# A change to a kernel

A Trainium2 kernel in Tile. Each change is traced through the code before it is run; then its result is given, and at the end why.

## The inputs

From the reference program:

~~~python
D_MODEL = 1024
BATCH = 1
SEQ = 512
DEPTH = 1
CHUNK = 64
CONV_WIDTH = D_MODEL // 2
CONV_GROUPS = 8
CONV_K = 3
ATTN_HEADS = 8
HEAD_DIM = 64
ATTN_WIDTH = ATTN_HEADS * HEAD_DIM
N_BRANCH = 2
Q_BLOCK = 128
FFN_HIDDEN = 2816
FFN_CONV_K = 3
EPS = 1e-6
IN_SPLITS = (CONV_WIDTH, CONV_WIDTH, CONV_WIDTH, ATTN_WIDTH, ATTN_WIDTH, ATTN_WIDTH, ATTN_HEADS, N_BRANCH * D_MODEL)
IN_WIDTH = sum(IN_SPLITS)
kernel_name = "hybrid_gated_conv_fox_convffn"
_drawn_inputs = setup_inputs
def setup_inputs(seed: int = 0) -> dict:
    key = jax.random.key(seed)
    ks = jax.random.split(key, 16)
    f32 = jnp.float32
    L = DEPTH
    x = jax.random.normal(ks[0], (BATCH, SEQ, D_MODEL), f32)
    norm_mix_g = 1.0 + 0.02 * jax.random.normal(ks[1], (L, D_MODEL), f32)
    w_in = jax.random.normal(ks[2], (L, D_MODEL, IN_WIDTH), f32) * D_MODEL ** -0.5
    b_f = 2.0 + 0.5 * jax.random.normal(ks[3], (L, ATTN_HEADS), f32)
    b_gate = 0.02 * jax.random.normal(ks[4], (L, N_BRANCH * D_MODEL), f32)
    conv_mix_w = jax.random.normal(ks[5], (L, CONV_K, CONV_WIDTH), f32) * CONV_K ** -0.5
    w_out_conv = jax.random.normal(ks[6], (L, CONV_WIDTH, D_MODEL), f32) * CONV_WIDTH ** -0.5
    w_out_attn = jax.random.normal(ks[7], (L, ATTN_WIDTH, D_MODEL), f32) * ATTN_WIDTH ** -0.5
    w_o = jax.random.normal(ks[8], (L, D_MODEL, D_MODEL), f32) * D_MODEL ** -0.5
    norm_ffn_g = 1.0 + 0.02 * jax.random.normal(ks[9], (L, D_MODEL), f32)
    w_up = jax.random.normal(ks[10], (L, D_MODEL, 2 * FFN_HIDDEN), f32) * D_MODEL ** -0.5
    conv_ffn_w = jax.random.normal(ks[11], (L, FFN_CONV_K, 2 * FFN_HIDDEN), f32) * FFN_CONV_K ** -0.5
    w_down = jax.random.normal(ks[12], (L, FFN_HIDDEN, D_MODEL), f32) * FFN_HIDDEN ** -0.5
    norm_f_g = 1.0 + 0.02 * jax.random.normal(ks[13], (D_MODEL,), f32)
    return {"x": x, "norm_mix_g": norm_mix_g, "w_in": w_in, "b_f": b_f, "b_gate": b_gate,
            "conv_mix_w": conv_mix_w, "w_out_conv": w_out_conv, "w_out_attn": w_out_attn,
            "w_o": w_o, "norm_ffn_g": norm_ffn_g, "w_up": w_up, "conv_ffn_w": conv_ffn_w,
            "w_down": w_down, "norm_f_g": norm_f_g}
def setup_inputs(seed=0):
    import zlib
    import numpy as np
    out = dict(_drawn_inputs(seed))
    spreads = {}
    factors = {'norm_mix_g': 2.673, 'b_gate': 8.0, 'norm_ffn_g': 11.562, 'norm_f_g': 7.506}
    for name, (base, spread) in spreads.items():
        noise = np.random.default_rng([zlib.crc32(name.encode()), seed]).standard_normal(out[name].shape)
        drawn = base * np.exp(spread * noise) if base else spread * noise
        out[name] = __import__('jax').numpy.asarray(drawn.astype(out[name].dtype))
    for name, factor in factors.items():
        out[name] = (out[name] * factor).astype(out[name].dtype)
    return out
~~~

## The kernel

This version passes the check below.

~~~python
from contextlib import ExitStack
import concourse.bass as bass
import concourse.tile as tile
from concourse import mybir
from concourse.masks import make_identity
from concourse._compat import with_exitstack
F32 = mybir.dt.float32
F32R = mybir.dt.float32r
AF = mybir.ActivationFunctionType
ALU = mybir.AluOpType
P = 128
D = 1024
S = 512
KB = D // P
NT = S // P
H = 8
HD = 64
CW = 512
FFN = 2816
NP = FFN // P
EPS = 1e-6
PIN = True
NWARM = 10
NPP = 4
NCT = 5
POOL_OUT = (1, 3, 5)
BIG = 1e30
G1, G2, GF, BG, CM, CF, BF = 0, 8, 16, 24, 40, 52, 184
ME, MO = 185, 186
NV = 187
VW = 4 * HD + H
WC = 2 * (S + H)
@with_exitstack
def block_kernel(ctx, tc, xT, vecs, wv, win, wmix, wo, wup, wdn, outT):
    nc = tc.nc
    PSUM = bass.MemoryType.PSUM
    cp = ctx.enter_context(tc.tile_pool(name="cp", bufs=1))
    wp = ctx.enter_context(tc.tile_pool(name="wp", bufs=2))
    ps = ctx.enter_context(tc.tile_pool(name="ps", bufs=1, space=PSUM))
    def keep(ins):
        return tc.keep_in_program_order(ins) if PIN else ins
    def bank(i, name):
        return ps.tile([P, S], F32, tag=f"b{i}", name=name)
    def ring(*ids):
        st = [0]
        def f(name):
            st[0] += 1
            return bank(ids[(st[0] - 1) % len(ids)], name)
        return f
    vec = cp.tile([P, NV], F32, tag="vec", name="vec")
    nc.gpsimd.dma_start(vec, vecs)
    def col(i):
        return vec[:, i : i + 1]
    ident = cp.tile([P, P], F32, tag="ident", name="ident")
    make_identity(nc, ident)
    ones = cp.tile([P, P], F32, tag="ones", name="ones")
    nc.vector.memset(ones, 1.0)
    strip = cp.tile([P, S], F32, tag="strip", name="strip")
    nc.gpsimd.memset(strip, 0.0)
    nc.gpsimd.affine_select(
        out=strip[:, 3 * P :],
        in_=strip[:, 3 * P :],
        compare_op=ALU.is_ge,
        fill=BIG,
        base=0,
        pattern=[[-1, P]],
        channel_multiplier=1,
    )
    tbl = cp.tile([P, 1], F32, tag="tbl", name="tbl")
    nc.scalar.activation(tbl, ones[:, :1], AF.Exp)
    warm = bank(7, "warm")
    for i in range(NWARM):
        keep(nc.tensor.matmul(warm[:, :P], ones, ones, start=True, stop=True))
    def chunk(src, name, ncol=D, dve=False):
        raw = wp.tile([P, WC], F32, tag="raw", name=f"raw_{name}", bufs=3)[:, :ncol]
        nc.sync.dma_start(raw, src)
        hi = wp.tile([P, WC], F32R, tag="whi", name=f"whi_{name}", bufs=2)[:, :ncol]
        lo = wp.tile([P, WC], F32R, tag="wlo", name=f"wlo_{name}", bufs=2)[:, :ncol]
        if dve:
            nc.vector.tensor_copy(hi, raw)
        else:
            nc.scalar.activation(hi, raw, AF.Copy)
        nc.vector.tensor_sub(lo, raw, hi.bitcast(F32))
        return hi, lo
    def mm3(out, wh, wl, xh, xl, start, stop):
        keep(nc.tensor.matmul(out, wh, xh, start=start, stop=False))
        keep(nc.tensor.matmul(out, wl, xh, start=False, stop=False))
        keep(nc.tensor.matmul(out, wh, xl, start=False, stop=stop))
    ex = cp.tile([P, NT], F32, tag="ex", name="ex")
    nc.gpsimd.memset(ex, -0.5)
    def rstd_col(sums, n, bc, name):
        pc = bank(bc, f"pc_{name}")
        for i, sq in enumerate(sums):
            for t in range(n):
                keep(nc.tensor.matmul(
                    pc[:, t : t + 1], sq[:, t * P : (t + 1) * P], ones[:, 0:1],
                    start=i == 0 and t == 0, stop=i == len(sums) - 1 and t == n - 1,
                ))
        ms = cp.tile([P, NT], F32, tag="ms", name=f"ms_{name}", bufs=2)
        nc.vector.tensor_scalar(ms[:, :n], pc[:, :n], 1.0 / D, EPS, op0=ALU.mult, op1=ALU.add)
        rc = cp.tile([P, NT], F32, tag="rc", name=f"rc_{name}", bufs=2)
        nc.gpsimd.tensor_tensor(rc[:, :n], ms[:, :n], ex[:, :n], op=ALU.pow)
        dg = cp.tile([P, NT, P], F32, tag="dg", name=f"dg_{name}")
        for t in range(n):
            nc.vector.tensor_scalar_mul(dg[:, t, :], ident, rc[:, t : t + 1])
        return rc, dg
    def rstd_bc(dg, n, bb, name):
        pb = bank(bb, f"pb_{name}")
        keep(nc.tensor.matmul(
            pb[:, : n * P], ones, dg.rearrange("p a b -> p (a b)")[:, : n * P], start=True, stop=True
        ))
        return pb
    def rstd_sb(pb, name):
        rb = cp.tile([P, S], F32, tag="rb", name=f"rb_{name}")
        nc.scalar.activation(rb, pb, AF.Copy)
        return rb
    ab = ExitStack()
    abp = ab.enter_context(tc.tile_pool(name="abp", bufs=1))
    xgh = abp.tile([P, KB, S], F32R, tag="xgh", name="xgh")
    xgl = abp.tile([P, KB, S], F32R, tag="xgl", name="xgl")
    oth = abp.tile([P, 4, S], F32R, tag="oth", name="oth")
    otl = abp.tile([P, 4, S], F32R, tag="otl", name="otl")
    ych = abp.tile([P, 4, S], F32R, tag="ych", name="ych")
    ycl = abp.tile([P, 4, S], F32R, tag="ycl", name="ycl")
    at = ExitStack()
    ap = at.enter_context(tc.tile_pool(name="ap", bufs=1, side="right"))
    def ct(name):
        return ap.tile([P, S], F32, tag="ct", name=name, bufs=NCT)
    vh = ap.tile([P, NT, 4, 3, HD], F32R, tag="vh", name="vh")
    vl = ap.tile([P, NT, 4, 3, HD], F32R, tag="vl", name="vl")
    for t in (vh, vl):
        nc.gpsimd.memset(t.bitcast(F32)[:, :, :, 1, :], 0.0)
    ssq = cp.tile([P, S], F32, tag="ssq", name="ssq1")
    pa = [bank(t, f"pa{t}") for t in range(NT)]
    pb_ = [bank(4 + t, f"pb{t}") for t in range(NT // 2)]
    pb = [pb_[t // 2][:, (t % 2) * 4 * HD : (t % 2 + 1) * 4 * HD] for t in range(NT)]
    xs2 = None
    for kb in range(KB):
        if kb % 2 == 0:
            xs2 = ap.tile([P, 2, S], F32, tag="qt" if kb < 4 else "ka", name=f"xs{kb}", bufs=2)
        xs = xs2[:, kb % 2, :]
        nc.sync.dma_start(xs, xT[:, kb, :])
        wh, wl = chunk(wv[kb], f"v{kb}", S + H, kb == 0)
        nc.scalar.activation(xgh[:, kb, :], xs, AF.Copy, scale=col(G1 + kb))
        nc.vector.scalar_tensor_tensor(
            xgl[:, kb, :], xs, col(G1 + kb), xgh.bitcast(F32)[:, kb, :], op0=ALU.mult, op1=ALU.subtract
        )
        if kb == 0:
            nc.scalar.activation(ssq, xs, AF.Square)
        else:
            sq = ap.tile([P, S], F32, tag="pp", name=f"sq{kb}", bufs=NPP)
            nc.scalar.activation(sq, xs, AF.Square)
            nc.gpsimd.tensor_add(ssq, ssq, sq)
        for t in range(NT):
            ts = slice(t * P, (t + 1) * P)
            xh, xl = xgh[:, kb, ts], xgl[:, kb, ts]
            mm3(pa[t][:, :VW], xh, xl, wh[:, :VW], wl[:, :VW], kb == 0, kb == KB - 1)
            mm3(pb[t], xh, xl, wh[:, VW:], wl[:, VW:], kb == 0 and t % 2 == 0, kb == KB - 1 and t % 2 == 1)
            if (kb, t) == (KB - 1, 0):
                rc1, dg1 = rstd_col([ssq], NT, 6, "n1")
    def proj(idx, name, evac, bank):
        st = {}
        def half(i):
            if i == 0:
                st["w"] = chunk(win[idx], name)
                st["p"] = bank(f"p_{name}")
            wh, wl = st["w"]
            for kb in range(4 * i, 4 * i + 4):
                ks = slice(kb * P, (kb + 1) * P)
                mm3(st["p"], wh[:, ks], wl[:, ks], xgh[:, kb, :], xgl[:, kb, :], kb == 0, kb == KB - 1)
            if i == 1:
                evac(st["p"])
        return [lambda: half(0), lambda: half(1)]
    QB = [ap.tile([P, 2, S], F32R, tag=f"qb{i}", name=f"qb{i}") for i in range(2)]
    KBt = [ap.tile([P, 2, S], F32R, tag=f"kb{i}", name=f"kb{i}") for i in range(2)]
    for t in (*QB, *KBt):
        nc.gpsimd.memset(t.bitcast(F32)[HD : HD + 4, :, :], 1.0)
    QT, KA = {}, {}
    def mv(dst, src):
        nc.sync.dma_start(dst.bitcast(F32), src.bitcast(F32))
    def put_f(dst, f0):
        mv(dst, fr[f0 : f0 + H + 1 : H, :])
    def evac_qk(pr, isq, late=None):
        def f(p):
            nm = f"{'q' if isq else 'k'}{pr}"
            t = ct(f"t_{nm}")
            if isq:
                nc.vector.scalar_tensor_tensor(t, p, -(HD ** -0.5), rb1, op0=ALU.mult, op1=ALU.mult)
            else:
                nc.vector.tensor_mul(t, p, rb1)
            hi = ap.tile([P, S], F32R, tag="qkh", name=f"h_{nm}", bufs=1)
            lo = ap.tile([P, S], F32R, tag="qkl", name=f"l_{nm}", bufs=1)
            nc.scalar.activation(hi, t, AF.Copy)
            nc.vector.tensor_sub(lo, t, hi.bitcast(F32))
            a = ap.tile([P, 2, S], F32R, tag="qt" if isq else "ka", name=f"a_{nm}", bufs=2)
            b = (QB if isq else KBt)[pr % 2]
            (QT if isq else KA)[pr] = a
            for e in range(2):
                hs = slice(e * HD, (e + 1) * HD)
                mv(a[:HD, e, :], hi[hs, :])
                mv(a[HD:, e, :], (lo if isq else hi)[hs, :])
                mv(b[:HD, e, :], (hi if isq else lo)[hs, :])
                h = 2 * pr + e
                f0 = h + (2 * H if isq else 0)
                r = HD + (0 if isq else 2)
                aux = (b[r : r + 2, e, :], f0)
                if late is None:
                    put_f(*aux)
                else:
                    late.append(aux)
        return f
    def taps(u, z, w):
        nc.scalar.activation(u, z, AF.Copy, scale=col(w + 2))
        nc.vector.scalar_tensor_tensor(
            u[:, 1:], z[:, : S - 1], col(w + 1), u[:, 1:], op0=ALU.mult, op1=ALU.add
        )
        nc.vector.scalar_tensor_tensor(
            u[:, 2:], z[:, : S - 2], col(w), u[:, 2:], op0=ALU.mult, op1=ALU.add
        )
    cst = {}
    def evac_cc(i):
        def f(p):
            cst[i] = ct(f"cc{i}")
            nc.vector.tensor_mul(cst[i], p, rb1)
        return f
    def evac_cin(i):
        def f(p):
            z, u = ct(f"z{i}"), ct(f"u{i}")
            nc.vector.tensor_mul(z, p, rb1)
            nc.gpsimd.tensor_mul(z, z, cst[i])
            taps(u, z, CM + 3 * i)
            cst[i] = u
        return f
    def evac_cb(i):
        def f(p):
            y = ct(f"y{i}")
            nc.vector.tensor_mul(y, p, rb1)
            nc.gpsimd.tensor_mul(y, y, cst[i])
            nc.scalar.activation(ych[:, i, :], y, AF.Copy)
            nc.vector.tensor_sub(ycl[:, i, :], y, ych.bitcast(F32)[:, i, :])
        return f
    PT, PA = {}, {}
    def scores(pr, e, qb):
        n = (qb + 1) * P
        nn = max(n, 256)
        qs = slice(qb * P, (qb + 1) * P)
        s = bank_s(f"s{pr}{e}{qb}")
        keep(nc.tensor.matmul(s[:, :nn], QT[pr][:, e, qs], KA[pr][:, e, :nn], start=True, stop=False))
        keep(nc.tensor.matmul(
            s[:, :nn], QB[pr % 2][: HD + 4, e, qs], KBt[pr % 2][: HD + 4, e, :nn], start=False, stop=True
        ))
        m = ap.tile([P, 4], F32, tag="m", name=f"m{pr}{e}{qb}", bufs=6)
        nc.vector.tensor_tensor_reduce(
            s[:, :n], s[:, :n], strip[:, S - n :], 1.0, 3.0e38, ALU.add, ALU.min, m[:, 0:1]
        )
        pt = ap.tile([P, S], F32, tag="pp", name=f"pp{pr}{e}{qb}", bufs=NPP)
        nc.scalar.activation(
            pt[:, :n], s[:, :n], AF.Exp, scale=-1.0, bias=m[:, 0:1], accum_out=m[:, 1:2]
        )
        nc.vector.reciprocal(m[:, 2:3], m[:, 1:2])
        nc.gpsimd.tensor_scalar(pt[:, :n], pt[:, :n], m[:, 2:3], 0.0, op0=ALU.mult, op1=ALU.add)
        PA[pr, e, qb] = pt
    def transp(pr, e, qb):
        n = (qb + 1) * P
        half, r = qb // 2, qb % 2
        if r == 0:
            PT[pr, e, half] = [
                ap.tile([P, 2 * half + 2, 2 * P], F32R, tag=f"pt{x}{half}", name=f"pt{x}{pr}{e}{half}", bufs=2) for x in "hl"
            ]
        th, tl = PT[pr, e, half]
        pt = PA.pop((pr, e, qb))
        tp = bank_t(f"tp{pr}{e}{qb}")
        for kb in range(qb + 1):
            ks = slice(kb * P, (kb + 1) * P)
            keep(nc.tensor.transpose(tp[:, ks], pt[:, ks], ident))
        rs = slice(r * P, (r + 1) * P)
        src = tp[:, :n].rearrange("p (a b) -> p a b", b=P)
        nc.scalar.activation(th[:, : qb + 1, rs], src, AF.Copy)
        nc.vector.tensor_sub(tl[:, : qb + 1, rs], src, th.bitcast(F32)[:, : qb + 1, rs])
    def attend(pr, half):
        o = bank(7, f"o{pr}{half}")
        nk = 2 * half + 2
        for e in range(2):
            th, tl = PT.pop((pr, e, half))
            for kb in range(nk):
                cs = slice(P, 2 * P) if kb == nk - 1 else slice(0, 2 * P)
                wh = vh[:, kb, pr, e : e + 2, :].rearrange("p a b -> p (a b)")
                wl = vl[:, kb, pr, e : e + 2, :].rearrange("p a b -> p (a b)")
                mm3(
                    o[:, cs], wh, wl, th[:, kb, cs], tl[:, kb, cs],
                    e == 0 and kb == 0, e == 1 and kb == nk - 1,
                )
        hs = slice(half * 2 * P, (half + 1) * 2 * P)
        nc.scalar.activation(oth[:, pr, hs], o[:, : 2 * P], AF.Copy)
        nc.vector.tensor_sub(otl[:, pr, hs], o[:, : 2 * P], oth.bitcast(F32)[:, pr, hs])
    def run_all(fs):
        for f in fs:
            f()
    fr = ap.tile([4 * H, S], F32R, tag="fr", name="fr")
    zn = ap.tile([P, NT, 4, H], F32, tag="zn", name="zn")
    for t in range(NT):
        src = pa[t][:, 4 * HD : VW].unsqueeze(1).to_broadcast([P, 4, H])
        nc.vector.tensor_scalar_mul(zn[:, t], src, rc1[:, t : t + 1])
    def forget():
        n = 4 * H
        bf, me, mo = vec[:n, BF : BF + 1], vec[:n, ME : ME + 1], vec[:n, MO : MO + 1]
        z, e, o = ct("fz")[:n, :], ct("fe")[:n, :], ct("fo")[:n, :]
        nc.scalar.activation(e, pz[:n, :], AF.Abs, bias=bf)
        nc.scalar.activation(e, e, AF.Exp, scale=-1.0)
        nc.scalar.activation(e, e, AF.Ln, bias=1.0)
        nc.vector.tensor_scalar(z, pz[:n, :], bf, 0.0, op0=ALU.add, op1=ALU.min)
        nc.vector.tensor_sub(z, z, e)
        nc.gpsimd.memset(o, 1.0)
        nc.vector.tensor_tensor_scan(e, o, z, 0.0, op0=ALU.mult, op1=ALU.add)
        hi = ap.tile([n, S], F32R, tag="ct", name="fh", bufs=NCT)
        nc.scalar.activation(hi, e, AF.Copy)
        nc.vector.tensor_sub(e, e, hi.bitcast(F32))
        nc.vector.tensor_scalar_mul(e, e, mo)
        nc.vector.scalar_tensor_tensor(fr, hi.bitcast(F32), me, e, op0=ALU.mult, op1=ALU.add)
    for t in range(NT):
        for g, (p, w) in enumerate(((pa[t], 4 * HD), (pb[t], 4 * HD))):
            src = p[:, :w].rearrange("p (a b c) -> p a b c", a=2, b=2)
            for e in range(2):
                pr = slice(2 * g, 2 * g + 2)
                nc.scalar.activation(vh[:, t, pr, 2 * e, :], src[:, :, e, :], AF.Copy, scale=rc1[:, t : t + 1])
                nc.vector.scalar_tensor_tensor(
                    vl[:, t, pr, 2 * e, :], src[:, :, e, :], rc1[:, t : t + 1],
                    vh.bitcast(F32)[:, t, pr, 2 * e, :], op0=ALU.mult, op1=ALU.subtract,
                )
    aux0 = []
    f0, f1 = proj(12, "q0", evac_qk(0, True, aux0), ring(7))
    f0()
    rb1 = rstd_sb(rstd_bc(dg1, NT, 6, "n1"), "n1")
    f1()
    run_all(proj(16, "k0", evac_qk(0, False, aux0), ring(6)))
    pz = bank(7, "pz")
    for t in range(NT):
        keep(nc.tensor.transpose(
            pz[: 4 * H, t * P : (t + 1) * P], zn[:, t].rearrange("p a b -> p (a b)"), ident
        ))
    forget()
    for a in aux0:
        put_f(*a)
    run_all(proj(13, "q1", evac_qk(1, True), ring(0)))
    run_all(proj(17, "k1", evac_qk(1, False), ring(1)))
    acc, bank_s, bank_t = ring(0, 1, 2), ring(3, 4), ring(5, 6)
    def conv(i):
        return (
            proj(4 + i, f"cc{i}", evac_cc(i), acc)
            + proj(8 + i, f"cin{i}", evac_cin(i), acc)
            + proj(i, f"cb{i}", evac_cb(i), acc)
        )
    def qk(pr):
        return proj(12 + pr, f"q{pr}", evac_qk(pr, True), acc) + proj(16 + pr, f"k{pr}", evac_qk(pr, False), acc)
    fill = conv(0) + qk(2) + conv(1) + qk(3) + conv(2) + conv(3)
    units = [(pr, e, qb) for pr in range(4) for hf in range(2) for qb in (2 * hf, 2 * hf + 1) for e in range(2)]
    LT, LA = 3, 5
    for i in range(max(len(units) + LA, len(fill))):
        if i < len(units):
            scores(*units[i])
        if i < len(fill):
            fill[i]()
        if 0 <= i - LT < len(units):
            transp(*units[i - LT])
        if 0 <= i - LA < len(units):
            pr, e, qb = units[i - LA]
            if e == 1 and qb % 2 == 1:
                attend(pr, qb // 2)
    at.close()
    acc = ring(*range(8))
    xp = ctx.enter_context(tc.tile_pool(name="xp", bufs=1, side="right"))
    x1 = xp.tile([P, KB, S], F32, tag="x1", name="x1")
    x1h = xp.tile([P, KB, S], F32R, tag="x1h", name="x1h")
    x1l = xp.tile([P, KB, S], F32R, tag="x1l", name="x1l")
    mg = ExitStack()
    mp = mg.enter_context(tc.tile_pool(name="mp", bufs=1))
    mh = mp.tile([P, KB, S], F32R, tag="mh", name="mh")
    ml = mp.tile([P, KB, S], F32R, tag="ml", name="ml")
    def mt(name):
        return mp.tile([P, S], F32, tag="mt", name=name, bufs=6)
    def evac_gate(idx, dst):
        def f(p):
            g = mt(f"g{idx}")
            nc.vector.tensor_mul(g, p, rb1)
            nc.scalar.activation(g, g, AF.Sigmoid, bias=col(BG + idx))
            dst.append(g)
        return f
    for j in range(KB):
        gs = []
        run_all(proj(20 + j, f"ga{j}", evac_gate(j, gs), acc))
        run_all(proj(28 + j, f"gb{j}", evac_gate(8 + j, gs), acc))
        wh, wl = chunk(wmix[j], f"mix{j}")
        yc, ya = acc(f"yc{j}"), acc(f"ya{j}")
        for pp, hh, ll, o in ((yc, ych, ycl, 0), (ya, oth, otl, 4)):
            for k in range(4):
                ks = slice((o + k) * P, (o + k + 1) * P)
                mm3(pp, wh[:, ks], wl[:, ks], hh[:, k, :], ll[:, k, :], k == 0, k == 3)
        a, b = gs
        nc.vector.tensor_mul(a, a, yc)
        nc.vector.tensor_mul(b, b, ya)
        nc.gpsimd.tensor_add(a, a, b)
        nc.scalar.activation(mh[:, j, :], a, AF.Copy)
        nc.vector.tensor_sub(ml[:, j, :], a, mh.bitcast(F32)[:, j, :])
    ssq2 = cp.tile([P, S], F32, tag="ssq", name="ssq2", bufs=1)
    def square_into(ssq, x, first, pool, name):
        if first:
            nc.scalar.activation(ssq, x, AF.Square)
        else:
            sq = pool.tile([P, S], F32, tag="sq", name=name, bufs=2)
            nc.scalar.activation(sq, x, AF.Square)
            nc.gpsimd.tensor_add(ssq, ssq, sq)
    def lead(srcs, names, xh, xl, mid=None, late=None):
        w = [chunk(s, n) for s, n in zip(srcs, names)]
        p = [acc(f"p_{n}") for n in names]
        def part(i, kbs):
            for kb in kbs:
                ks = slice(kb * P, (kb + 1) * P)
                mm3(p[i], w[i][0][:, ks], w[i][1][:, ks], xh[:, kb, :], xl[:, kb, :], kb == 0, kb == KB - 1)
        part(0, range(KB - 1))
        if mid is not None:
            mid()
        part(1, range(4))
        part(0, (KB - 1,))
        part(1, range(4, KB))
        if late is not None:
            late()
        return p
    def block(src, name, xh, xl):
        wh, wl = chunk(src, name)
        q = acc(f"p_{name}")
        for kb in range(KB):
            ks = slice(kb * P, (kb + 1) * P)
            mm3(q, wh[:, ks], wl[:, ks], xh[:, kb, :], xl[:, kb, :], kb == 0, kb == KB - 1)
        return q
    po = None
    for j in range(KB):
        if j == 0:
            po = lead([wo[0], wo[1]], ["wo0", "wo1"], mh, ml)
        p = po[j] if j < 2 else block(wo[j], f"wo{j}", mh, ml)
        xr = mt(f"xr{j}")
        nc.sync.dma_start(xr, xT[:, j, :])
        nc.vector.tensor_add(x1[:, j, :], p, xr)
        nc.scalar.activation(x1h[:, j, :], x1[:, j, :], AF.Copy, scale=col(G2 + j))
        nc.vector.scalar_tensor_tensor(
            x1l[:, j, :], x1[:, j, :], col(G2 + j), x1h.bitcast(F32)[:, j, :],
            op0=ALU.mult, op1=ALU.subtract,
        )
        square_into(ssq2, x1[:, j, :], j == 0, mp, f"sq2_{j}")
    mg.close()
    ab.close()
    fp = ctx.enter_context(tc.tile_pool(name="fp", bufs=1))
    gh = fp.tile([P, NP, S], F32R, tag="gh", name="gh")
    gl = fp.tile([P, NP, S], F32R, tag="gl", name="gl")
    rb2 = None
    for j in range(NP):
        uu = []
        if j == 0:
            nrm = {}
            def mid():
                nrm["c"] = rstd_col([ssq2], NT, 6, "n2")
            def late():
                nrm["b"] = rstd_sb(rstd_bc(nrm["c"][1], NT, 7, "n2"), "n2")
            pu = lead([wup[0], wup[1]], ["up00", "up01"], x1h, x1l, mid, late)
            rb2 = nrm["b"]
        for s_ in range(2):
            p = pu[s_] if j == 0 else block(wup[2 * j + s_], f"up{j}{s_}", x1h, x1l)
            z = fp.tile([P, S], F32, tag="fz", name=f"fz{j}{s_}", bufs=3)
            nc.vector.tensor_mul(z, p, rb2)
            u = fp.tile([P, S], F32, tag="fu", name=f"fu{j}{s_}", bufs=4)
            taps(u, z, CF + 3 * (2 * j + s_))
            uu.append(u)
        a, b = uu
        nc.scalar.activation(a, a, AF.Silu)
        nc.gpsimd.tensor_mul(a, a, b)
        nc.scalar.activation(gh[:, j, :], a, AF.Copy)
        nc.vector.tensor_sub(gl[:, j, :], a, gh.bitcast(F32)[:, j, :])
    ssq3 = cp.tile([P, S], F32, tag="ssq", name="ssq3")
    def down(j, c):
        k0 = 8 * c
        nk = min(8, NP - k0)
        wh, wl = chunk(wdn[j, :, k0 * P : (k0 + nk) * P], f"dn{j}{c}", nk * P)
        def f(p, ts):
            for k in range(nk):
                ks = slice(k * P, (k + 1) * P)
                kb = k0 + k
                mm3(p, wh[:, ks], wl[:, ks], gh[:, kb, ts], gl[:, kb, ts], kb == 0, kb == NP - 1)
        return f
    full = slice(0, S)
    for j in range(KB - 1):
        p = bank(j % 4, f"pd{j}")
        for c in range(3):
            down(j, c)(p, full)
        nc.vector.tensor_add(x1[:, j, :], p, x1[:, j, :])
        square_into(ssq3, x1[:, j, :], j == 0, fp, f"sq3_{j}")
        nc.scalar.activation(x1[:, j, :], x1[:, j, :], AF.Copy, scale=col(GF + j))
    j = KB - 1
    halves = [slice(0, S // 2), slice(S // 2, S)]
    ph = [bank(3, "pdA")[:, : S // 2], bank(4, "pdB")[:, : S // 2]]
    def finish(i):
        hs = halves[i]
        x7 = x1[:, j, hs]
        nc.vector.tensor_add(x7, ph[i], x7)
        sq = fp.tile([P, S], F32, tag="sq", name=f"sq3_7{i}", bufs=2)[:, : S // 2]
        nc.scalar.activation(sq, x7, AF.Square)
        _, dg = rstd_col([ssq3[:, hs], sq], 2, 5 + i, f"n3{i}")
        pb = rstd_bc(dg, 2, 0 + i, f"n3{i}")[:, : S // 2]
        nc.scalar.activation(x7, x7, AF.Copy, scale=col(GF + j))
        rb = fp.tile([P, S // 2], F32, tag="rb3", name=f"rb3{i}")
        nc.scalar.activation(rb, pb, AF.Copy)
        for g in range(4):
            for m in (2 * g, 2 * g + 1):
                if m in POOL_OUT:
                    nc.gpsimd.tensor_mul(x1[:, m, hs], x1[:, m, hs], rb)
                else:
                    nc.vector.tensor_mul(x1[:, m, hs], x1[:, m, hs], pb)
            eng = nc.sync if g % 2 == 0 else nc.scalar
            eng.dma_start(outT[:, 2 * g : 2 * g + 2, hs], x1[:, 2 * g : 2 * g + 2, hs])
    d0 = down(j, 0)
    for i in range(2):
        d0(ph[i], halves[i])
    d12 = [down(j, c) for c in (1, 2)]
    for i in range(2):
        for d in d12:
            d(ph[i], halves[i])
        finish(i)
_INS = ["xT", "vecs", "wv", "win", "wmix", "wo", "wup", "wdn"]
_OUTS = [((P, KB, S), "float32")]
def _layout(i):
    import numpy as np
    i = {k: np.asarray(v) for k, v in i.items()}
    f = np.float32
    def cols(v):
        return v.reshape(-1, P).T
    def taps(w):
        return w.reshape(3, -1, P).transpose(2, 1, 0)
    def blocks(w):
        k, n = w.shape
        return w.reshape(k // P, P, n // P, P).transpose(2, 1, 0, 3).reshape(n // P, P, k)
    x = i["x"][0]
    wi = i["w_in"][0]
    vecs = np.zeros((P, NV), f)
    vecs[:, G1 : G1 + 8] = cols(i["norm_mix_g"][0])
    vecs[:, G2 : G2 + 8] = cols(i["norm_ffn_g"][0])
    vecs[:, GF : GF + 8] = cols(i["norm_f_g"])
    vecs[:, BG : BG + 16] = cols(i["b_gate"][0])
    vecs[:, CM : CM + 12] = taps(i["conv_mix_w"][0]).reshape(P, 12)
    cf = taps(i["conv_ffn_w"][0])
    cf = np.stack([cf[:, :NP], cf[:, NP:]], axis=2)
    vecs[:, CF : CF + 132] = cf.reshape(P, 132)
    for g, (me, mo) in enumerate(((1, 0), (0, 1), (-1, 0), (0, -1))):
        vecs[g * H : (g + 1) * H, BF] = i["b_f"][0]
        vecs[g * H : (g + 1) * H, ME] = me
        vecs[g * H : (g + 1) * H, MO] = mo
    wqk = wi[:, 3 * CW : 3 * CW + 2 * S]
    wvv = wi[:, 3 * CW + 2 * S : 3 * CW + 3 * S]
    o = 3 * CW + 3 * S
    wf = wi[:, o : o + H]
    win = np.concatenate([blocks(wi[:, : 3 * CW]), blocks(wqk), blocks(wi[:, o + H :])])
    wv = np.concatenate([wvv[:, : 4 * HD], wf, wvv[:, 4 * HD :]], axis=1).reshape(KB, P, S + H)
    wmix = np.concatenate([i["w_out_conv"][0], i["w_out_attn"][0]], axis=0)
    wup = blocks(i["w_up"][0])
    wup = np.stack([wup[:NP], wup[NP:]], axis=1).reshape(2 * NP, P, D)
    return {
        "xT": x.T.reshape(KB, P, S).transpose(1, 0, 2),
        "vecs": vecs,
        "wv": wv,
        "win": win,
        "wmix": blocks(wmix),
        "wo": blocks(i["w_o"][0]),
        "wup": wup,
        "wdn": blocks(i["w_down"][0]),
    }
def kernel(**inputs):
    import numpy as _np
    import concourse.bacc as _bacc
    import concourse.tile as _tile
    from concourse import mybir as _mybir
    from concourse.bass_utils import run_bass_kernel_spmd as _run
    laid = _layout(inputs)
    nc = _bacc.Bacc("TRN2", target_bir_lowering=False, num_devices=1)
    arrays, args = {}, []
    for name in _INS:
        a = _np.ascontiguousarray(laid[name])
        arrays[f"in_{name}_dram"] = a
        args.append(nc.dram_tensor(f"in_{name}_dram", a.shape, _mybir.dt.from_np(a.dtype), kind="ExternalInput").ap())
    for i, (shape, dtype) in enumerate(_OUTS):
        dt = _mybir.dt.from_np(_np.dtype(dtype))
        args.append(nc.dram_tensor(f"out_{i}_dram", shape, dt, kind="ExternalOutput").ap())
    with _tile.TileContext(nc) as tc:
        block_kernel(tc, *args)
    r = _run(nc, [arrays], core_ids=[0])
    got = r.results[0]["out_0_dram"]
    return _np.ascontiguousarray(got.transpose(1, 0, 2).reshape(D, S).T).reshape(1, S, D)
~~~

## The check

Each version is built for the chip and then run in the instruction-level simulator with its race detector on. The run must end, and the outputs must be finite and agree with the reference within bounds. A version can fail by a data race, a semaphore race, a deadlock, NaN or inf, wrong values, a read of memory that it has not written, or a refusal by the build. The simulator fills memory that was never written with NaN and refuses most reads of bytes that still belong to an earlier tile. Tile gives a tile its slot at its first write; tiles of one tag take their slots in the order in which the code first writes them, while other ready work may be reordered; a deadlock over slots is found when the kernel is built.

## Change 1, to the kernel above

~~~diff
--- before.py
+++ after.py
@@ -23,7 +23,6 @@
 NWARM = 10
 NPP = 4
 NCT = 5
-POOL_OUT = (1, 3, 5)
 BIG = 1e30
 G1, G2, GF, BG, CM, CF, BF = 0, 8, 16, 24, 40, 52, 184
 ME, MO = 185, 186
@@ -71,12 +70,12 @@
     warm = bank(7, "warm")
     for i in range(NWARM):
         keep(nc.tensor.matmul(warm[:, :P], ones, ones, start=True, stop=True))
-    def chunk(src, name, ncol=D, dve=False):
+    def chunk(src, name, ncol=D, first=False):
         raw = wp.tile([P, WC], F32, tag="raw", name=f"raw_{name}", bufs=3)[:, :ncol]
-        nc.sync.dma_start(raw, src)
+        (nc.scalar if first else nc.sync).dma_start(raw, src)
         hi = wp.tile([P, WC], F32R, tag="whi", name=f"whi_{name}", bufs=2)[:, :ncol]
         lo = wp.tile([P, WC], F32R, tag="wlo", name=f"wlo_{name}", bufs=2)[:, :ncol]
-        if dve:
+        if first:
             nc.vector.tensor_copy(hi, raw)
         else:
             nc.scalar.activation(hi, raw, AF.Copy)
@@ -151,13 +150,23 @@
             sq = ap.tile([P, S], F32, tag="pp", name=f"sq{kb}", bufs=NPP)
             nc.scalar.activation(sq, xs, AF.Square)
             nc.gpsimd.tensor_add(ssq, ssq, sq)
-        for t in range(NT):
-            ts = slice(t * P, (t + 1) * P)
-            xh, xl = xgh[:, kb, ts], xgl[:, kb, ts]
-            mm3(pa[t][:, :VW], xh, xl, wh[:, :VW], wl[:, :VW], kb == 0, kb == KB - 1)
-            mm3(pb[t], xh, xl, wh[:, VW:], wl[:, VW:], kb == 0 and t % 2 == 0, kb == KB - 1 and t % 2 == 1)
-            if (kb, t) == (KB - 1, 0):
-                rc1, dg1 = rstd_col([ssq], NT, 6, "n1")
+        def vmm(t, x, w, start, stop):
+            xt = x[:, kb, t * P : (t + 1) * P]
+            keep(nc.tensor.matmul(pa[t][:, :VW], xt, w[:, :VW], start=start, stop=stop))
+            keep(nc.tensor.matmul(
+                pb[t], xt, w[:, VW:], start=start and t % 2 == 0, stop=stop and t % 2 == 1
+            ))
+        trio = ((xgh, wh), (xgh, wl), (xgl, wh))
+        if kb == 0:
+            for i, (x, w) in enumerate(trio):
+                for t in range(NT):
+                    vmm(t, x, w, i == 0, False)
+        else:
+            for t in range(NT):
+                for i, (x, w) in enumerate(trio):
+                    vmm(t, x, w, False, kb == KB - 1 and i == 2)
+                if (kb, t) == (KB - 1, 0):
+                    rc1, dg1 = rstd_col([ssq], NT, 6, "n1")
     def proj(idx, name, evac, bank):
         st = {}
         def half(i):
@@ -317,28 +326,36 @@
         nc.vector.tensor_sub(e, e, hi.bitcast(F32))
         nc.vector.tensor_scalar_mul(e, e, mo)
         nc.vector.scalar_tensor_tensor(fr, hi.bitcast(F32), me, e, op0=ALU.mult, op1=ALU.add)
+    def evac_v(g, t):
+        p = (pa, pb)[g][t]
+        src = p[:, : 4 * HD].rearrange("p (a b c) -> p a b c", a=2, b=2)
+        pr = slice(2 * g, 2 * g + 2)
+        for e in range(2):
+            nc.scalar.activation(vh[:, t, pr, 2 * e, :], src[:, :, e, :], AF.Copy, scale=rc1[:, t : t + 1])
+            nc.vector.scalar_tensor_tensor(
+                vl[:, t, pr, 2 * e, :], src[:, :, e, :], rc1[:, t : t + 1],
+                vh.bitcast(F32)[:, t, pr, 2 * e, :], op0=ALU.mult, op1=ALU.subtract,
+            )
+    for t in (0, 1):
+        evac_v(1, t)
     for t in range(NT):
-        for g, (p, w) in enumerate(((pa[t], 4 * HD), (pb[t], 4 * HD))):
-            src = p[:, :w].rearrange("p (a b c) -> p a b c", a=2, b=2)
-            for e in range(2):
-                pr = slice(2 * g, 2 * g + 2)
-                nc.scalar.activation(vh[:, t, pr, 2 * e, :], src[:, :, e, :], AF.Copy, scale=rc1[:, t : t + 1])
-                nc.vector.scalar_tensor_tensor(
-                    vl[:, t, pr, 2 * e, :], src[:, :, e, :], rc1[:, t : t + 1],
-                    vh.bitcast(F32)[:, t, pr, 2 * e, :], op0=ALU.mult, op1=ALU.subtract,
-                )
+        evac_v(0, t)
+    for t in (2, 3):
+        evac_v(1, t)
     aux0 = []
     f0, f1 = proj(12, "q0", evac_qk(0, True, aux0), ring(7))
     f0()
     rb1 = rstd_sb(rstd_bc(dg1, NT, 6, "n1"), "n1")
     f1()
-    run_all(proj(16, "k0", evac_qk(0, False, aux0), ring(6)))
-    pz = bank(7, "pz")
+    f0, f1 = proj(16, "k0", evac_qk(0, False, aux0), ring(6))
+    pz = bank(4, "pz")
     for t in range(NT):
         keep(nc.tensor.transpose(
             pz[: 4 * H, t * P : (t + 1) * P], zn[:, t].rearrange("p a b -> p (a b)"), ident
         ))
+    f0()
     forget()
+    f1()
     for a in aux0:
         put_f(*a)
     run_all(proj(13, "q1", evac_qk(1, True), ring(0)))
@@ -355,19 +372,23 @@
     fill = conv(0) + qk(2) + conv(1) + qk(3) + conv(2) + conv(3)
     units = [(pr, e, qb) for pr in range(4) for hf in range(2) for qb in (2 * hf, 2 * hf + 1) for e in range(2)]
     LT, LA = 3, 5
-    for i in range(max(len(units) + LA, len(fill))):
-        if i < len(units):
+    gp = []
+    fill += proj(20, "ga0", gp.append, acc) + proj(28, "gb0", gp.append, acc)
+    n = len(units)
+    for i in range(n + LA):
+        if i < n:
             scores(*units[i])
-        if i < len(fill):
-            fill[i]()
-        if 0 <= i - LT < len(units):
+        take = 1 if i < n + LA - 1 else len(fill)
+        for _ in range(min(take, len(fill))):
+            fill.pop(0)()
+        if 0 <= i - LT < n:
             transp(*units[i - LT])
-        if 0 <= i - LA < len(units):
+        if 0 <= i - LA < n:
             pr, e, qb = units[i - LA]
             if e == 1 and qb % 2 == 1:
                 attend(pr, qb // 2)
     at.close()
-    acc = ring(*range(8))
+    acc = ring(3, 4, 5, 6, 0, 1, 2, 7)
     xp = ctx.enter_context(tc.tile_pool(name="xp", bufs=1, side="right"))
     x1 = xp.tile([P, KB, S], F32, tag="x1", name="x1")
     x1h = xp.tile([P, KB, S], F32R, tag="x1h", name="x1h")
@@ -387,8 +408,12 @@
         return f
     for j in range(KB):
         gs = []
-        run_all(proj(20 + j, f"ga{j}", evac_gate(j, gs), acc))
-        run_all(proj(28 + j, f"gb{j}", evac_gate(8 + j, gs), acc))
+        if j == 0:
+            evac_gate(0, gs)(gp[0])
+            evac_gate(8, gs)(gp[1])
+        else:
+            run_all(proj(20 + j, f"ga{j}", evac_gate(j, gs), acc))
+            run_all(proj(28 + j, f"gb{j}", evac_gate(8 + j, gs), acc))
         wh, wl = chunk(wmix[j], f"mix{j}")
         yc, ya = acc(f"yc{j}"), acc(f"ya{j}")
         for pp, hh, ll, o in ((yc, ych, ycl, 0), (ya, oth, otl, 4)):
@@ -479,8 +504,8 @@
         k0 = 8 * c
         nk = min(8, NP - k0)
         wh, wl = chunk(wdn[j, :, k0 * P : (k0 + nk) * P], f"dn{j}{c}", nk * P)
-        def f(p, ts):
-            for k in range(nk):
+        def f(p, ts, a=0, b=nk):
+            for k in range(a, b):
                 ks = slice(k * P, (k + 1) * P)
                 kb = k0 + k
                 mm3(p, wh[:, ks], wl[:, ks], gh[:, kb, ts], gl[:, kb, ts], kb == 0, kb == NP - 1)
@@ -496,33 +521,36 @@
     j = KB - 1
     halves = [slice(0, S // 2), slice(S // 2, S)]
     ph = [bank(3, "pdA")[:, : S // 2], bank(4, "pdB")[:, : S // 2]]
-    def finish(i):
+    def fin_sum(i):
         hs = halves[i]
         x7 = x1[:, j, hs]
         nc.vector.tensor_add(x7, ph[i], x7)
         sq = fp.tile([P, S], F32, tag="sq", name=f"sq3_7{i}", bufs=2)[:, : S // 2]
         nc.scalar.activation(sq, x7, AF.Square)
-        _, dg = rstd_col([ssq3[:, hs], sq], 2, 5 + i, f"n3{i}")
+        nc.scalar.activation(x7, x7, AF.Copy, scale=col(GF + j))
+        return sq
+    def fin_col(i, sq):
+        return rstd_col([ssq3[:, halves[i]], sq], 2, 5 + i, f"n3{i}")[1]
+    def fin_out(i, dg):
+        hs = halves[i]
         pb = rstd_bc(dg, 2, 0 + i, f"n3{i}")[:, : S // 2]
-        nc.scalar.activation(x7, x7, AF.Copy, scale=col(GF + j))
-        rb = fp.tile([P, S // 2], F32, tag="rb3", name=f"rb3{i}")
-        nc.scalar.activation(rb, pb, AF.Copy)
-        for g in range(4):
-            for m in (2 * g, 2 * g + 1):
-                if m in POOL_OUT:
-                    nc.gpsimd.tensor_mul(x1[:, m, hs], x1[:, m, hs], rb)
-                else:
-                    nc.vector.tensor_mul(x1[:, m, hs], x1[:, m, hs], pb)
-            eng = nc.sync if g % 2 == 0 else nc.scalar
-            eng.dma_start(outT[:, 2 * g : 2 * g + 2, hs], x1[:, 2 * g : 2 * g + 2, hs])
+        for g, (a, b) in enumerate(((0, 1), (1, 3), (3, 5), (5, 7), (7, 8))):
+            for m in range(a, b):
+                nc.vector.tensor_mul(x1[:, m, hs], x1[:, m, hs], pb)
+            (nc.sync, nc.scalar)[g % 2].dma_start(outT[:, a:b, hs], x1[:, a:b, hs])
     d0 = down(j, 0)
     for i in range(2):
         d0(ph[i], halves[i])
-    d12 = [down(j, c) for c in (1, 2)]
-    for i in range(2):
-        for d in d12:
-            d(ph[i], halves[i])
-        finish(i)
+    d1, d2 = down(j, 1), down(j, 2)
+    d1(ph[0], halves[0])
+    d2(ph[0], halves[0])
+    sqA = fin_sum(0)
+    d1(ph[1], halves[1])
+    dgA = fin_col(0, sqA)
+    d2(ph[1], halves[1])
+    sqB = fin_sum(1)
+    fin_out(0, dgA)
+    fin_out(1, fin_col(1, sqB))
 _INS = ["xT", "vecs", "wv", "win", "wmix", "wo", "wup", "wdn"]
 _OUTS = [((P, KB, S), "float32")]
 def _layout(i):
~~~

### Trace

1. Hunks in order.
 - `POOL_OUT` is deleted.
 - `chunk(..., first=)`: the raw load for kb 0 is issued from `nc.scalar`; tags raw/whi/wlo.
 - V projection: `vmm` and `trio` reorder the matmuls into `pa` (banks 0-3) and `pb_` (banks 4, 5).
 - `evac_v`: the order of the evacuations of banks 0-5 into `vh`/`vl`.
 - k0 is split around `forget()`, and `pz` moves from bank 7 to bank 4; tag `ct` is met in a new order.
 - Main loop: `fill` gains ga0 and gb0 through the old `acc` (banks 0, 1, 2); `gp` keeps their tiles; the loop pops.
 - `acc = ring(3, 4, 5, 6, 0, 1, 2, 7)` replaces `ring(*range(8))`.
 - Gate loop: j = 0 evacuates `gp` instead of projecting.
 - `down`'s `f` gains `a`, `b`.
 - Tail: `finish` becomes `fin_sum`, `fin_col`, `fin_out`; output in five pieces, tag rb3 gone.

2. Load from ACT. `(nc.scalar if first else nc.sync).dma_start(raw, src)` is a plain fp32 copy into SBUF, legal from that queue. Its readers `tensor_copy(hi, raw)` and `tensor_sub` are tracked through the tile. Closed. `POOL_OUT` has no remaining use, since `fin_out` does not name it.

3. Does the new V order break accumulation in the shared banks 4 and 5? kb 0, i 0: t 0 writes `pb[0]` with start, clearing bank 4's bits; t 1 writes `pb[1]`, columns 256-511, without start, onto clear bits, so it overwrites. t 2 starts bank 5 and t 3 overwrites the other half. For i 1 and 2 no start is given, so all add. The Trainium skill's PSUM page states this idiom: first_mm only on the first matmul issued in that bank, later groups in disjoint columns. Each `pa[t]` has its own bank and one start. kb 3: start False throughout, 24 matmuls. kb 7: stop falls on i == 2, and for `pb` only on odd t. `rc1, dg1` are assigned once at (7, 0), after the last `ssq` add has been traced. The same three products reach each output. Closed.

4. `evac_v`. Trips are (1,0), (1,1), (0,0)..(0,3), (1,2), (1,3): all eight (g, t) pairs once. `(pa, pb)[g][t]` with `[:, : 4 * HD]` is 256 columns in both cases, which splits as a=2, b=2, c=64. `vl` reads the `vh` piece just written. Column block 1 of `vh` keeps its memset zeros. Closed.

5. `pz` in bank 4. The previous b4 tile is `pb_[0]`, whose last readers are `evac_v(1, 0)` and `evac_v(1, 1)`, traced before. The next b4 tile is the second score tile, after `forget` has read `pz`. Bank 6 goes pc_n1, pb_n1, p_k0; pb_n1 is read by `rstd_sb` before k0's first matmul. `ct` first writes are now t_q0, fe, fz, fo, fh, then t_k0. With five slots the sixth waits for t_q0, whose readers are `hi` and `lo` of q0, both independent of k0. `aux0` is drained after `f1()`, with `fr` written in `forget`. No cycle here.

6. Main loop counts. `conv` gives 6 halves, four times 24; `qk` gives 4, twice 8; total 32, plus 4 gate halves = 36. `n` = 32, so i runs 0..36; `take` is 1 for i 0..35 and pops all 36; at i 36 nothing remains. At i 16, pr 2 scores start, with qk(2) popped at 6..9; pr 3 starts at 24, with qk(3) popped at 16..19. Old `acc` calls: 12 + 4 = 16, so ga0 is call index 16, bank 1, and gb0 index 17, bank 2. They stay live until `evac_gate(0, gs)(gp[0])` and `evac_gate(8, gs)(gp[1])`. The scores, transposes and attends run on banks 3-7 meanwhile. Closed.

7. The new ring, counted from zero over ids (3, 4, 5, 6, 0, 1, 2, 7). Gate loop j 0 takes only yc0 (index 0, bank 3) and ya0 (index 1, bank 4). j 1: ga1 bank 5, gb1 bank 6, yc1 bank 0, ya1 bank 1. Bank 1 still held ga0, but it was read at j 0. j 1..7 take 4 each = 28, so 30 calls are spent.
 Output projection: wo0 is index 30, ids[6] = bank 2; wo1 index 31, bank 7; wo2..wo7 are indices 32..37, banks 3, 4, 5, 6, 0, 1.
 FFN `lead`: up00 index 38, bank 2; up01 index 39, ids[7] = bank 7.

8. Does up01 in bank 7 meet a fixed bank? In the same `lead`, `late()` runs `rstd_sb(rstd_bc(nrm["c"][1], NT, 7, "n2"), "n2")`, so pb_n2 is also tag b7, in a pool with `bufs=1`. Order of first writes: up01 in `part(1, range(4))`, pb_n2 after `part(1, range(4, KB))`. So pb_n2 needs the slot that up01 holds.
 Who frees up01? Its only reader is `nc.vector.tensor_mul(z, p, rb2)` at s_ 1. That reads `rb2 = nrm["b"]`, which `nc.scalar.activation(rb, pb, AF.Copy)` writes from pb_n2. So pb_n2's matmul waits for up01's release, the release waits for the multiply, the multiply waits for rb2, and rb2 waits for pb_n2's matmul.

9. Can the cycle be escaped? `bank` gives tag `b7` one slot, and no other copy of up01 is made before the multiply. Later FFN matmuls are traced after `late` and free nothing in b7. For the old arrangement the count was 32 gate calls plus 8, index 40 on `range(8)`, so up00 was bank 0 and up01 bank 1, clear of 6 and 7. The two calls moved out to the old `acc`, together with the permuted ids, brought up01 onto bank 7. `mid` with bank 6: the prior tile is wo5 (index 35, ids[3]), released by its residual add, so it is fine.

10. Tail. `down` binds `b=nk` at definition: 8, 8, 6. d1 and d2 occupy both whi/wlo slots after d0's last use, traced before them. `dg` has one slot: `fin_out(0, dgA)` reads it before `fin_col(1, sqB)` rewrites it. Banks 5, 6, 0, 1 are free of live tiles. `tensor_mul(x1, x1, pb)` has one PSUM input, legal on VectorE. Pieces 0:1, 1:3, 3:5, 5:7, 7:8 cover all eight blocks. `fin_sum` squares x7 before scaling it. Closed.

11. Weighing. Every other altered place closes. The bank 7 cycle between up01 and pb_n2 is independent of timing and is met while slots are assigned, before any simulated run. The forecast is a slot deadlock found at build.

Verdict before the run: it deadlocks (chance of passing: 3 in 100).

### Result

The version deadlocked.

~~~text
DeadlockException: Deadlock detected!
Tile pb_n2_3196 (needed by I-3197, InstMatmult from kernel.py::108) is waiting for a slot of tag 'b7' of pool 'ps' (bufs=1); all of that tag's slots are held by p_up01_3133.
Tile whi_up20_3296 (needed by I-3298, InstActivation from kernel.py::81) is waiting for a slot of tag 'whi' of pool 'wp' (bufs=2); all of that tag's slots are held by whi_up10_3218, whi_up11_3255.
Tile raw_up31_3409 (needed by I-3410, InstDMACopy from kernel.py::75) is waiting for a slot of tag 'raw' of pool 'wp' (bufs=3); all of that tag's slots are held by raw_up20_3294, raw_up21_3331, raw_up30_3372.
If the tiles on a line above must be live at the same time, raise bufs= for their tag or give some of them another tag.
  line 617, in kernel: with _tile.TileContext(nc) as tc:
~~~

## Trying a fix

Step 8 found this: pb_n2_3196 waits for tag b7, held by p_up01_3133. The whi_up20 and raw_up31 lines likely back up behind it. The broadcast needs a bank free without rb2; bank 6 frees once `ms` reads pc_n2, keeping the new ring.

~~~diff
--- before.py
+++ after.py
@@ -485,5 +485,5 @@
                 nrm["c"] = rstd_col([ssq2], NT, 6, "n2")
             def late():
-                nrm["b"] = rstd_sb(rstd_bc(nrm["c"][1], NT, 7, "n2"), "n2")
+                nrm["b"] = rstd_sb(rstd_bc(nrm["c"][1], NT, 6, "n2"), "n2")
             pu = lead([wup[0], wup[1]], ["up00", "up01"], x1h, x1l, mid, late)
             rb2 = nrm["b"]
~~~

With up00 in bank 2 and up01 in bank 7, pb_n2 follows pc_n2 in bank 6, as the n1 pair does. Its wait ends with `ms`, which needs no rb2. The next b6 tile is up11's successor, up21 at index 43, first written after `rstd_sb` is traced. The added risk is a fault in the reordered tail or in the longer-lived gate tiles that the build stopped short of; the counts there close. Chance of passing: 91 in 100.

The patched version passed the check.

The pass confirms the patched program in build and simulation; it was not run on a chip, and no hunk of the change was tested alone. The patch cures the cycle and undoes none of the change. It adds almost no order, since pb_n2 needs `dg`, which already waits for pc_n2's reader. Another place to mend is the start or order of the FFN's ring. "up11's successor" is wrong: up20 at index 42, bank 5, comes between up11 and up21.

## Why change 1 failed

The rule comes from `bank`: each tag of pool `ps` has one slot, so a tile whose reader depends on a later tile must not share that tile's tag. Before the change the gate loop made 32 calls and the output projection 8. That put up00 at index 40 and up01 at index 41, banks 0 and 1, clear of the norm's fixed banks 6 and 7.

On a chip. The build stops while the instructions are being ordered, so no program exists and nothing reaches a chip.

The trace in hindsight. The forecast was right, and steps 7 and 8 decided it.

Step 9 is false where it says that the moved calls "together with the permuted ids, brought up01 onto bank 7". The two missing calls did that alone, since `range(8)` at index 39 is also bank 7. Of the two `lead` tiles, the permutation moved only up00, index 38, from bank 6 to bank 2.

The other counts hold on recount: 36 fill halves over i 0..35, ga0 and gb0 on banks 1 and 2, and wo5 on bank 6 before pc_n2. The patched version keeps the rest of the change and passes, which supports steps 2 to 6 and 10.

To carry over. When a change adds or removes calls to a rotating bank ring, or reorders its banks, recount the index and the bank of every later tile from that ring. Compare those banks with the fixed ones, here 6 and 7 for the norm, that are written while the ring tile is live and that its reader depends on.
